# A change to a kernel

A Trainium2 kernel in raw Bass. Each change is traced through the code before it is run; then its result is given, and at the end why.

## The inputs

From the reference program:

~~~python
D_MODEL = 1024
BATCH = 1
SEQ = 512
DEPTH = 2
GRID_W = 64
CTX_LEN = 256
HEAD_DIM = 64
A_HEADS = 8
A_KV_HEADS = 2
B_HEADS = 8
WIN_R = 8
WIN_C = 16
C_HEADS = 4
C_DK = 128
C_DV = 128
CONV_K = 5
CHUNK = 64
Q_BLOCK = 128
D_FF = 4 * D_MODEL
N_BRANCH = 3
ROPE_BASE = 10000.0
EPS = 1e-6
A_Q = A_HEADS * HEAD_DIM
A_KV = A_KV_HEADS * HEAD_DIM
B_W = B_HEADS * HEAD_DIM
C_K = C_HEADS * C_DK
C_V = C_HEADS * C_DV
BRANCH_W = A_Q
IN_SPLITS = (A_Q, A_KV, A_KV, B_W, B_W, B_W, 2 * C_K + C_V, C_V, 2 * C_HEADS, 2 * C_HEADS, N_BRANCH * D_MODEL)
IN_OFFSETS = [int(o) for o in np.cumsum(IN_SPLITS)[:-1]]
N_IN = sum(IN_SPLITS)
F32 = jnp.float32
kernel_name = 'hybrid_dit_gqa_natten_gdelta'
_drawn_inputs = setup_inputs
def setup_inputs(seed: int = 0) -> dict:
    key = jax.random.key(seed)
    ks = jax.random.split(key, 24)
    def nrm(k, shape, scale):
        return scale * jax.random.normal(k, shape, F32)
    def gain(k, shape):
        return 1.0 + 0.02 * jax.random.normal(k, shape, F32)
    dt = jnp.exp(jax.random.uniform(ks[10], (DEPTH, 2, C_HEADS), F32, math.log(1e-3), math.log(1e-1)))
    return {
        'x': nrm(ks[0], (BATCH, SEQ, D_MODEL), 1.0),
        'c': nrm(ks[1], (BATCH, D_MODEL), 1.0),
        'ctx': nrm(ks[2], (BATCH, CTX_LEN, D_MODEL), 1.0),
        'c_ctx': nrm(ks[3], (D_MODEL,), 1.0),
        'w_mod': nrm(ks[4], (DEPTH, D_MODEL, 6 * D_MODEL), 0.5 * D_MODEL ** -0.5),
        'b_mod': nrm(ks[5], (DEPTH, 6 * D_MODEL), 0.01),
        'norm_mix': gain(ks[6], (DEPTH, D_MODEL)),
        'w_in': nrm(ks[7], (DEPTH, D_MODEL, N_IN), D_MODEL ** -0.5),
        'q_norm_a': gain(ks[8], (DEPTH, HEAD_DIM)),
        'k_norm_a': gain(ks[9], (DEPTH, HEAD_DIM)),
        'rpb_b': nrm(ks[11], (DEPTH, B_HEADS, 2 * WIN_R - 1, 2 * WIN_C - 1), 0.1),
        'conv_c': nrm(ks[12], (DEPTH, CONV_K, 2 * C_K + C_V), CONV_K ** -0.5),
        'a_log_c': jnp.log(jax.random.uniform(ks[13], (DEPTH, 2, C_HEADS), F32, 1.0, 16.0)),
        'dt_bias_c': dt + jnp.log(-jnp.expm1(-dt)),
        'o_norm_c': gain(ks[14], (DEPTH, C_DV)),
        'w_branch': nrm(ks[15], (DEPTH, N_BRANCH, BRANCH_W, D_MODEL), BRANCH_W ** -0.5),
        'w_out': nrm(ks[16], (DEPTH, D_MODEL, D_MODEL), D_MODEL ** -0.5),
        'norm_ffn': gain(ks[17], (DEPTH, D_MODEL)),
        'w_ffn1': nrm(ks[18], (DEPTH, D_MODEL, D_FF), D_MODEL ** -0.5),
        'w_ffn2': nrm(ks[19], (DEPTH, D_FF, D_MODEL), D_FF ** -0.5),
        'norm_final': gain(ks[20], (D_MODEL,)),
    }
def setup_inputs(seed=0):
    import zlib
    import numpy as np
    out = dict(_drawn_inputs(seed))
    spreads = {}
    factors = {'b_mod': 2.698,
     'norm_mix': 8.0,
     'q_norm_a': 8.0,
     'k_norm_a': 8.0,
     'rpb_b': 23.861,
     'o_norm_c': 8.0,
     'norm_ffn': 4.414,
     'norm_final': 8.768}
    for name, (base, spread) in spreads.items():
        noise = np.random.default_rng([zlib.crc32(name.encode()), seed]).standard_normal(out[name].shape)
        drawn = base * np.exp(spread * noise) if base else spread * noise
        out[name] = jnp.asarray(drawn.astype(out[name].dtype))
    for name, factor in factors.items():
        out[name] = (out[name] * factor).astype(out[name].dtype)
    return out
~~~

## The kernel

This version passes the check below. Parts that the changes do not touch are left out, as marked.

~~~python
from contextlib import ExitStack
import numpy as np
import concourse.bass as bass
from concourse import mybir
F32 = mybir.dt.float32
F32R = mybir.dt.float32r
ALU = mybir.AluOpType
ACT = mybir.ActivationFunctionType
AX = mybir.AxisListType
P = 128
D = 1024
KC = D // P
LAT, CTX = 512, 256
TOK = LAT + CTX
TT, LT = TOK // P, LAT // P
DEPTH = 2
GRID_W, ROWS = 64, LAT // 64
HD = 64
A_H, A_KV, B_H, C_H = 8, 2, 8, 4
WIN_R, WIN_C = 8, 16
# ... lines 21 to 24 left out
SCALE = HD ** -0.5
O_QA, O_KA, O_VA, O_QB, O_KB, O_VB, O_QKV, O_Z, O_BETA, O_A, O_GATE = (
    int(v) for v in np.cumsum([0, 512, 128, 128, 512, 512, 512, 1536, 512, 8, 8]))
# ... lines 28 to 35 stand in the diff
    c = np.zeros((P, C_N), np.float32)
    i = np.arange(P)
    same = (i[:, None] // 64) == (i[None, :] // 64)
    c[:, C_ID:C_ID + P] = np.eye(P)
    c[:, C_ONE:C_ONE + P] = 1
    c[:, C_BLK:C_BLK + P] = same
    for m in range(0, P, 2):
        c[m + 1, C_ROT + m] = -1
# ... lines 44 to 51 stand in the diff
    pos = np.where((pair < 16)[:, None], (t // GRID_W)[None, :], (t % GRID_W)[None, :]).astype(np.float32)
    ang = pos * freq[pair % 16][:, None]
    c[:, C_COS:C_COS + LAT] = np.cos(ang)
    c[:, C_SIN:C_SIN + LAT] = np.sin(ang)
    half = i // 64
    for pat, (q0, k0) in enumerate(((2, 1), (0, 0), (6, 4))):
        col = 8 * (q0 + half) + i % 8
        c0 = np.clip(col - WIN_C // 2, 0, GRID_W - WIN_C)
# ... lines 60 to 67 left out
    def mark(self, *key, by=1):
        self.n += by
        self.book[(self.name,) + key] = self.n
        return self.sem, by
    def at(self, *key):
        if self.book["final"]:
            return self.sem, self.book[(self.name,) + key]
        return self.sem, 1
def program(nc, a, out, x_store, skew, bias_rows, z_store, book):
    book["final"] = book.get("final", False)
    with ExitStack() as ctx:
        def sb(name, shape):
            return ctx.enter_context(nc.sbuf_tensor(name, shape, F32))
# ... lines 81 to 89 left out
        cst = sb("cst", [P, C_N])
# ... lines 91 to 99 left out
        R = sb("R", [P, RN])
# ... lines 101 to 108 left out
        def r(at, *shape):
            n = int(np.prod(shape))
            v = R[:, at:at + n]
            if len(shape) == 2:
                v = v.rearrange("p (a b) -> p a b", a=shape[0])
            if len(shape) == 3:
                v = v.rearrange("p (a b c) -> p a b c", a=shape[0], b=shape[1])
            return v
        ident, ones, blk, rot = (cst[:, c:c + P] for c in (C_ID, C_ONE, C_BLK, C_ROT))
        oC, oA, oB = r(0, 4, TOK), r(3072, 4, TOK), r(6144, 4, TOK)
        S0 = 9216
# ... lines 120 to 122 left out
        xT = r(XT0, KC, TOK)
        fin_T = r(0, KC, TOK)
# ... lines 125 to 132 stand in the diff
        csq, crr = r(U0 + 4096, 2, TOK), r(U0 + 6144, 2, TOK)
        vT4 = r(12288, 4, TOK)
        baT = r(9216, TOK)
        siluz, z_early = r(U0, 4, TOK), r(U0 + 9216, 4, TOK)
        osq = r(6144, TT, 512)
        bg = sb("bg", [P, TT, 16])
        gt = sb("gt", [P, TT, 8])
        gtmp = sb("gtmp", [P, TT, 8])
        gcs = sb("gcs", [P, TT, 32])
        gex = sb("gex", [P, TT, 4, 8])
        nbeta = sb("nbeta", [P, TT, 8])
# ... lines 144 to 157 left out
        mT = r(S0, KC, TOK)
        gsig = r(S0 + 6144, 2, TOK)
        prow = sb("prow", [P, P])
        craw_c = sb("craw_c", [P, 2, KC])
# ... lines 162 to 168 stand in the diff
        m_cum, m_strict, m_aq = ("UI", "LI"), ("LS", "US"), ("UI", "LI")
        def want_out(l, t):
            return l == 0 or t < LT
# ... lines 172 to 182 stand in the diff
        w_full = [ctx.enter_context(nc.semaphore(f"w_full{i}")) for i in range(NRAW)]
        params_in, cond_in, consts_in = sig("params_in"), sig("cond_in"), sig("consts_in")
# ... lines 185 to 189 left out
        act_done, dve_done, pool_done, pe_done = sig("act_done"), sig("dve_done"), sig("pool_done"), sig("pe_done")
        abc_in, out_done, skewed, z_saved, z_back = (sig(n) for n in ("abc_in", "out_done", "skewed", "z_saved", "z_back"))
# ... lines 192 to 194 left out
        def take(pe, *key):
            n = turn["n"]
            turn["n"] += 1
            book[("ps",) + key] = n
            if n >= 4:
                pe.wait_ge(ps_free[n % 4], 2 * (n // 4))
            return PS[n % 4]
        def full(*key):
            n = book.get(("ps",) + key, 0) if book["final"] else 0
            return ps_full[n % 4], n // 4 + 1
        def filled(*key):
            return ps_full[book[("ps",) + key] % 4], 1
        def pair(*key):
            return PS[book.get(("ps",) + key, 0) % 4]
        def free(*key, by=2):
            return ps_free[book.get(("ps",) + key, 0) % 4], by
        def read(*key):
            n = book.get(("ps",) + key, 0) if book["final"] else 0
            return ps_free[n % 4], 2 * (n // 4 + 1)
        def read_first(*key):
            sem, n = read(*key)
            return sem, n - 1
# ... lines 217 to 227 left out
        def cols(w, l, c0, n=P, r0=0, rn=KC):
# ... lines 229 to 301 left out
        def _(pe):
# ... lines 303 to 353 left out
            def attention(l):
# ... lines 355 to 357 left out
                for p in range(len(work) + 2):
                    if p < len(work):
# ... lines 360 to 379 left out
                        for c0, (n0, n1) in runs:
                            for u in range(2):
                                lo = HD * u
# ... lines 383 to 386 left out
                    if p >= 2:
# ... lines 388 to 400 left out
                        for b in range(nk):
                            for u in range(2):
                                c0 = HD * (hp // 2 if br == "A" else 2 * hp + u)
# ... lines 404 to 410 left out
                        last.then_inc(*pe_done.mark("O", l, p - 2))
                    if 1 <= p <= len(work):
                        br, hp, t = work[p - 1]
                        nk = key_tiles(br, t)
                        for u in range(2):
                            pe.wait_ge(*act_done.at("exp", l, p - 1, u))
                            for b in range(nk):
                                to = PS[2][:, 512 * u + P * b:512 * u + P * b + P] if b < 4 else \
                                    PS[3][:, 256 * u + P * (b - 4):256 * u + P * (b - 4) + P]
# ... lines 420 to 425 stand in the diff
                    pe.wait_ge(*act_done.at("sq", l, which, k))
                    for t0, t1 in ((0, LAT), (LAT, TOK))[:1 if ntok == LAT else 2]:
                        last = mm(ps[:, t0:t1], ones, sq_n[:, k % 2, t0:t1], start=(k == 0), stop=(k == KC - 1))
                    if k < KC - 1:
                        last.then_inc(*pe_done.mark("ss", l, which, k))
                last.then_inc(*filled("ss", l, which))
            pe.wait_ge(*consts_in.at())
            for l in range(DEPTH):
# ... lines 434 to 454 left out
                for p in range(15):
# ... lines 456 to 471 left out
                    if p == 4:
# ... lines 473 to 483 left out
                        last.then_inc(*filled("gc", l))
                    if p >= 3 and c_order[p - 3] < 8:
# ... lines 486 to 490 left out
                        last.then_inc(*filled("css", l, j))
                    if 5 <= p < 9:
                        turn_values(("ktok", l, p - 5), kT[:, p - 5, :], dve_done.at("l2", l, p - 1), ktok)
                    if 6 <= p < 10:
                        turn_values(("vtok", l, p - 6), vT4[:, p - 6, :], act_done.at("silu", l, p + 2), vtok)
                gate_project(l, 3)
# ... lines 497 to 547 stand in the diff
                            turned = mod_steps.get((s, i))
# ... lines 549 to 552 left out
                    for d in range(2):
                        pe.wait_ge(*pool_done.at("kbe", l, s, d))
# ... lines 555 to 594 stand in the diff
                for t in range(TT if l == 0 else LT):
                    pe.wait_ge(*dve_done.at("onrm", l))
                    ps = take(pe, "oT", l, t)
                    for h in range(C_H):
                        last = tr(ps[:, h * P:h * P + P], Otok[:, t, h * P:h * P + P], ident)
                    last.then_inc(*filled("oT", l, t))
# ... lines 601 to 732 left out
        def _(act):
            A = nc.scalar.activation
# ... lines 735 to 778 left out
            for l in range(DEPTH):
# ... lines 780 to 803 left out
                for p in range(15):
# ... lines 805 to 830 left out
                    if p >= 3 and c_order[p - 3] < 8:
                        j = c_order[p - 3]
                        act.wait_ge(*full("css", l, j))
                        if j not in (4, 5):
                            act.wait_ge(*dve_done.at("l2", l, c_order[c_order.index(j) - 2] if j > 5 or j in (2, 3) else 6 + j))
# ... lines 836 to 842 left out
                act.dma_start(z_store[:, :, 0:nt], z_early[:, :, 0:nt]).then_inc(*z_saved.mark(l, by=16))
                act.wait_ge(*read("gc", l))
                A(gex[:, :, 0, :], gcs[:, :, 0:8], ACT.Exp).then_inc(*act_done.mark("gex0", l))
                A(gex[:, :, 2:4, :].rearrange("p t a b -> p t (a b)"), gcs[:, :, 16:32], ACT.Exp)\
# ... lines 847 to 885 stand in the diff
                for j in range(6):
# ... lines 887 to 889 left out
                    A(qk[:, j, 0:n], pair("qk", l, j)[:, 0:n], ACT.Copy).then_inc(*free("qk", l, j))
# ... lines 891 to 896 left out
                A(vraw[:, 0, :], pair("vaT", l)[:, 0:TOK], ACT.Copy).then_inc(*free("vaT", l))
# ... lines 898 to 900 left out
                for j in range(6):
# ... lines 902 to 909 left out
                    for x in (2 * j, 2 * j + 1):
# ... lines 911 to 913 left out
                        if x < 8:
                            act.wait_ge(*full(name, l, m))
                            dst, sc = (qB, kB)[x // 4][:, m, :], (SCALE, 1.0)[x // 4]
# ... lines 917 to 972 left out
        def _(dve):
            V = nc.vector
# ... lines 975 to 1060 left out
            for l in range(DEPTH):
# ... lines 1062 to 1101 left out
                for p in range(15):
                    if p < 12:
# ... lines 1104 to 1107 left out
                        for q in range(CONV):
                            tap = pcol[:, R_CONV + 12 * q + j:R_CONV + 12 * q + j + 1]
                            if q == 0:
                                ins = V.tensor_scalar(cacc[:, j % 2, 0:W], craw[:, j % 2, 0:W], tap, None, ALU.mult)
                            else:
                                dve.wait_ge(*dve_done.at("tap", l, j, q - 1))
                                ins = V.scalar_tensor_tensor(out=cacc[:, j % 2, 0:W], in0=craw[:, j % 2, q:q + W],
# ... lines 1115 to 1120 left out
                        V.tensor_copy(gcs[:, :, :], pair("gc", l)[:, 0:32 * TT].rearrange("p (t n) -> p t n", t=TT))\
                            .then_inc(*free("gc", l))
                    if p >= 3 and c_order[p - 3] < 8:
# ... lines 1124 to 1128 left out
                        V.scalar_tensor_tensor(out=x, in0=x, scalar=float(P) ** -0.5 if j < 4 else 1.0,
                                               in1=crr[:, j % 2, :], op0=ALU.mult, op1=ALU.mult)\
                            .then_inc(*dve_done.mark("l2", l, j))
# ... lines 1132 to 1137 left out
                dve.wait_ge(*read("gc", l))
# ... lines 1139 to 1141 left out
                V.tensor_tensor(gex[:, :, 0, :], gex[:, :, 0, :], bg[:, :, 0:8], ALU.mult)\
                    .then_inc(*dve_done.mark("gb", l))
# ... lines 1144 to 1182 stand in the diff
                                modulation_columns(*turned)
                            turned = mod_steps.get((s, i))
                            if turned:
                                modulation(*turned)
# ... lines 1187 to 1208 stand in the diff
                to = TT if l == 0 else LT
                dve.wait_ge(*pool_done.at("osq", l))
                V.tensor_reduce(small[:, 0:4 * to], osq[:, 0:to, :].rearrange("p t (h n) -> p (t h) n", h=C_H), AX.X,
                                ALU.add).then_inc(*dve_done.mark("oss", l))
# ... lines 1213 to 1216 left out
                V.tensor_tensor(ov, ov, along(small[:, 32:32 + 4 * to]), ALU.mult).then_inc(*dve_done.mark("onrm", l))
# ... lines 1218 to 1302 left out
        def _(pool):
# ... lines 1304 to 1345 left out
            for l in range(DEPTH):
# ... lines 1347 to 1367 left out
                if l == 0:
                    for c in range(8):
                        pool.dma_start(skew[:, :, c, :, :].rearrange("l h k e -> (l h) k e"),
                                       a["rpb_b"][:, :, :, 7 - c:31 - c].rearrange("l h k e -> (l h) k e"))\
                            .then_inc(*skewed.mark("columns", by=16))
                    pool.wait_ge(*skewed.at("columns"))
                    for rr in range(8):
# ... lines 1375 to 1425 stand in the diff
                        if s == TT - 1:
# ... lines 1427 to 1433 stand in the diff
                    pool.wait_ge(*read("so", l, 2 * TT - 1, d))
                G.tensor_tensor(osq[:, 0:to, :], Otok[:, 0:to, :], Otok[:, 0:to, :], ALU.mult)\
                    .then_inc(*pool_done.mark("osq", l))
# ... lines 1437 to 1530 left out
~~~

## The check

Each version is built for the chip and then run in the instruction-level simulator with its race detector on. The run must end, and the outputs must be finite and agree with the reference within bounds. A version can fail by a data race, a semaphore race, a deadlock, NaN or inf, wrong values, a read of memory that it has not written, or a refusal by the build. The simulator fills memory that was never written with NaN and refuses most reads of bytes that still belong to an earlier tile. The race detector takes semaphore waits and drains, with what follows from them, as order. Queue order serves between TensorE's matmuls and transposes, except in the row-tile case below; on another engine it does not order a compute instruction's write after an earlier compute instruction's read, whatever the distance. It also counts as data races, when nothing orders them, two engines on one PSUM bank and 32-partition quadrant, reads included; two matmuls from different row tiles of one tiling mode into one bank and quadrant; and two Pool instructions in which different Q7 cores both read or both write the same 16 partitions, the cores being counted from each operand's start partition. A wait on an engine's compute instruction covers its earlier compute instructions. Most reads of SBUF or PSUM bytes last written under another tensor's name are refused, padding included.

## Change 1, to the kernel above

~~~diff
--- before.py
+++ after.py
@@ -28,8 +28,9 @@
 SLOT = KC * P
 NRAW, NSPL = 3, 3
 GF = 4
-C_ID, C_ONE, C_BLK, C_ROT, C_UI, C_LI, C_US, C_LS, C_COS, C_SIN, C_MASK = (
-    int(v) for v in np.cumsum([0, P, P, P, P, P, P, P, P, LAT, LAT]))
+HALF = P // 2
+C_ID, C_ONE, C_BLK, C_ROT, C_UI, C_LI, C_TRI, C_IDH, C_COS, C_SIN, C_MASK = (
+    int(v) for v in np.cumsum([0, P, P, P, P, P, P, 4 * HALF, HALF, LAT, LAT]))
 C_N = C_MASK + 3 * 32
 R_BMOD, R_MIX, R_FFN, R_CONV, R_ONORM, R_QN, R_KN, R_FIN = 0, 48, 56, 64, 124, 125, 126, 127
 def constants():
@@ -44,8 +45,10 @@
         c[m, C_ROT + m + 1] = 1
     c[:, C_UI:C_UI + P] = same & (i[:, None] <= i[None, :])
     c[:, C_LI:C_LI + P] = same & (i[:, None] >= i[None, :])
-    c[:, C_US:C_US + P] = same & (i[:, None] < i[None, :])
-    c[:, C_LS:C_LS + P] = same & (i[:, None] > i[None, :])
+    row, col = (i % HALF)[:, None], np.arange(HALF)[None, :]
+    for n, tri in enumerate((row <= col, row >= col, row < col, row > col)):
+        c[:, C_TRI + HALF * n:C_TRI + HALF * n + HALF] = tri
+    c[:, C_IDH:C_IDH + HALF] = row == col
     t = np.arange(LAT)
     freq = (10000.0 ** (-np.arange(0, HD // 2, 2, dtype=np.float32) / np.float32(HD // 2))).astype(np.float32)
     pair = (i % HD) // 2
@@ -125,8 +128,11 @@
         qT, kT = r(0, 4, TOK), r(3072, 4, TOK)
         ktok, vtok, Otok = r(6144, TT, 512), r(9216, TT, 512), r(12288, TT, 512)
         U0 = 15360
-        rbuf, ebuf, wbuf, pbuf, p2buf, tbuf, xbuf, aqbuf, qdbuf, vbbuf = (
-            [r(U0 + (2 * b + d) * 512, 4, P) for d in range(2)] for b in range(10))
+        qdbuf = [[r(U0 + 5120 * d + 512 * b, 2, 4, HALF) for d in range(2)] for b in range(2)]
+        kbuf, vnbuf, vbbuf = ([r(U0 + 5120 * d + at, 4, P) for d in range(2)] for at in (1024, 2048, 4608))
+        cdbuf = [r(U0 + 5120 * d + 1536, 2, 4, HALF) for d in range(2)]
+        rbuf, wbuf, pbuf, p2buf, tbuf, t2buf, xbuf, aqbuf = (
+            [r(U0 + 5120 * d + at, 4, HALF) for d in range(2)] for at in range(2560, 4608, 256))
         state = r(U0 + 10240, 2, 8, P)
         craw = r(U0, 2, TOK + 8)
         cacc = r(U0 + 2048, 2, TOK + 8)
@@ -162,7 +168,8 @@
         mrow = sb("mrow", [P, P])
         orec = mrow
         tiles = ([4, 5, 0, 1, 2, 3], [5, 4, 3, 2, 1, 0])
-        masks = {k: cst[:, c:c + P] for k, c in (("UI", C_UI), ("LI", C_LI), ("US", C_US), ("LS", C_LS))}
+        masks = {k: cst[:, C_TRI + HALF * n:C_TRI + HALF * n + HALF] for n, k in enumerate(("UI", "LI", "US", "LS"))}
+        ident_half = cst[:, C_IDH:C_IDH + HALF]
         NG = FF // P // GF
         later_mods = [(0, cb) for cb in range(4, 12)] + [(1, cb) for cb in range(12)]
         mod_steps = {(4 * n // 3 // 5, 4 * n // 3 % 5): m for n, m in enumerate(later_mods)}
@@ -172,11 +179,11 @@
         def flat(v):
             return v.rearrange("p a b -> p (a b)")
         def over_heads(v):
-            return v.unsqueeze(1).to_broadcast([P, C_H, P])
+            return v.unsqueeze(1).to_broadcast([P, C_H, HALF])
         def along(v, n=P):
             return v.unsqueeze(2).to_broadcast([v.shape[0], v.shape[1], n])
         def power(d, i):
-            one, two = (pbuf[d], tbuf[d]), (p2buf[d], rbuf[d])
+            one, two = (pbuf[d], tbuf[d]), (p2buf[d], t2buf[d])
             return (*one, *two) if i % 2 == 0 else (*two, *one)
         ps_full = [ctx.enter_context(nc.semaphore(f"ps_full{i}")) for i in range(4)]
         ps_free = [ctx.enter_context(nc.semaphore(f"ps_free{i}")) for i in range(4)]
@@ -420,6 +427,35 @@
                                 last = tr(to, prob[br][(p - 1) % 2][:, u, b * P:b * P + P], ident)
                             last.then_inc(*pe_done.mark("T", l, p - 1, u))
                 pe.wait_ge(*dve_done.at("o", l, len(work) - 1))
+            def halves(out, left, right):
+                for h in range(C_H):
+                    for lo in (0, HALF):
+                        last = mm(out[lo:lo + HALF, h * HALF:h * HALF + HALF], left[lo:lo + HALF, h, :],
+                                  right[lo:lo + HALF, h, :], start=True, stop=True)
+                return last
+            def delta_decays(l, s, d):
+                pe.wait_ge(*pool_done.at("R", l, s, d))
+                ps = take(pe, "bc", l, s, d)
+                rows = [flat(rbuf[d])[lo:lo + HALF, :] for lo in (0, HALF)]
+                for c, lo in enumerate((0, HALF)):
+                    mm(ps[:, 512 * c:512 * c + 256], ones[lo:lo + HALF, :], rows[c], start=True, stop=True)
+                for c, lo in enumerate((0, HALF)):
+                    last = mm(ps[lo:lo + HALF, 256:512], ones[lo:lo + HALF, 0:HALF], rows[c], start=True, stop=True)
+                last.then_inc(*filled("bc", l, s, d))
+            def key_products(ps, right, t):
+                for h in range(C_H):
+                    for lo in (0, HALF):
+                        c0 = t * P + lo
+                        last = mm(ps[lo:lo + HALF, h * HALF:h * HALF + HALF], kT[:, h, c0:c0 + HALF],
+                                  right[:, h, c0:c0 + HALF], start=True, stop=True)
+                return last
+            def delta_keys(l, s, d):
+                key_products(take(pe, "G", l, s, d), kT, tiles[d][s]).then_inc(*filled("G", l, s, d))
+            def delta_queries(l, s, d):
+                key_products(take(pe, "Q", l, s, d), qT, tiles[d][s]).then_inc(*filled("Q", l, s, d))
+            def delta_turned(l, s, d):
+                pe.wait_ge(*dve_done.at("A", l, s, d))
+                halves(take(pe, "AT", l, s, d), pbuf[d], over_heads(ident_half)).then_inc(*filled("AT", l, s, d))
             def norm(l, which, ntok):
                 ps = take(pe, "ss", l, which)
                 for k in range(KC):
@@ -497,51 +533,27 @@
                 pe.wait_ge(*read("ktok", l, 3))
                 for s in range(TT):
                     for d in range(2):
-                        t = tiles[d][s]
-                        pe.wait_ge(*pool_done.at("R", l, s, d))
-                        ps = take(pe, "bc", l, s, d)
-                        mm(ps[:, 0:512], ones, flat(rbuf[d]), start=True, stop=True).then_inc(*filled("bc", l, s, d))
-                        ps = take(pe, "G", l, s, d)
-                        for h in range(C_H):
-                            kk = kT[:, h, t * P:t * P + P]
-                            last = mm(ps[:, h * P:h * P + P], kk, kk, start=True, stop=True)
-                        last.then_inc(*filled("G", l, s, d))
+                        delta_decays(l, s, d)
+                        delta_keys(l, s, d)
                     for d in range(2):
-                        t = tiles[d][s]
-                        ps = take(pe, "Q", l, s, d)
-                        for h in range(C_H):
-                            last = mm(ps[:, h * P:h * P + P], kT[:, h, t * P:t * P + P], qT[:, h, t * P:t * P + P],
-                                      start=True, stop=True)
-                        last.then_inc(*filled("Q", l, s, d))
+                        delta_queries(l, s, d)
                     for d in range(2):
-                        pe.wait_ge(*dve_done.at("A", l, s, d))
-                        ps = take(pe, "AT", l, s, d)
-                        for h in range(C_H):
-                            last = tr(ps[:, h * P:h * P + P], pbuf[d][:, h, :], ident)
-                        last.then_inc(*filled("AT", l, s, d))
+                        delta_turned(l, s, d)
                     turned = None
                     for i in range(5):
                         for d in range(2):
                             src, srcT, dst, dstT = power(d, i)
                             pe.wait_ge(*(read("pw", l, s, d, i - 1) if i else read("AT", l, s, d)))
                             ps = take(pe, "pw", l, s, d, i)
-                            for h in range(C_H):
-                                last = mm(ps[:, h * P:h * P + P], srcT[:, h, :], src[:, h, :], start=True, stop=True)
+                            last = halves(ps, srcT, src)
+                            if i < 4:
+                                last = halves(ps[:, 512:768], src, srcT)
                             last.then_inc(*filled("pw", l, s, d, i))
                         for d in range(2):
                             src, srcT, dst, dstT = power(d, i)
-                            if i < 4:
-                                pe.wait_ge(*read_first("pw", l, s, d, i))
-                                for h in range(C_H):
-                                    last = tr(pair("pw", l, s, d, i)[:, 512 + h * P:512 + h * P + P], dst[:, h, :], ident)
-                                last.then_inc(*pe_done.mark("pwT", l, s, d, i))
-                            else:
-                                pe.wait_ge(*read("pw", l, s, d, i))
+                            pe.wait_ge(*read("pw", l, s, d, i))
                             pe.wait_ge(*(read("X", l, s, d, i - 1) if i else dve_done.at("X0", l, s, d)))
-                            ps = take(pe, "X", l, s, d, i)
-                            for h in range(C_H):
-                                last = mm(ps[:, h * P:h * P + P], dst[:, h, :], xbuf[d][:, h, :], start=True, stop=True)
-                            last.then_inc(*filled("X", l, s, d, i))
+                            halves(take(pe, "X", l, s, d, i), dst, xbuf[d]).then_inc(*filled("X", l, s, d, i))
                         if l == 0:
                             if turned:
                                 modulation_columns(*turned)
@@ -555,40 +567,55 @@
                         pe.wait_ge(*read("X", l, s, d, 4))
                         ps = take(pe, "kcd", l, s, d)
                         for h in range(C_H):
-                            last = mm(ps[:, h * P:h * P + P], wbuf[d][:, h, :], xbuf[d][:, h, :], start=True, stop=True)
+                            for c, lo in enumerate((0, HALF)):
+                                c0 = 512 * c + h * HALF
+                                last = mm(ps[:, c0:c0 + HALF], kbuf[d][lo:lo + HALF, h, :], xbuf[d][lo:lo + HALF, h, :],
+                                          start=True, stop=True)
                         last.then_inc(*filled("kcd", l, s, d))
                     for c in range(2):
+                        n = 2 * s + c
+                        S = state[:, n % 2, :, :]
+                        chunk = (c, 1 - c)
+                        at = [HALF * cc for cc in chunk]
                         for d in range(2):
-                            t, cc, n = tiles[d][s], (c if d == 0 else 1 - c), 2 * s + c
-                            lo, hi = 64 * cc, 64 * cc + 64
-                            S = state[:, n % 2, :, :]
                             if c == 0:
                                 pe.wait_ge(*read("kcd", l, s, d))
                                 pe.wait_ge(*pool_done.at("vb", l, s, d))
-                            pe.wait_ge(*(read("so", l, n - 1, d) if n else dve_done.at("S0", l)))
-                            ps = take(pe, "vn", l, n, d)
-                            for h in range(C_H):
-                                o = ps[:, h * P:h * P + P]
-                                mm(o, ebuf[d][:, h, :], S[:, 4 * d + h, :], start=True, stop=False)
-                                last = mm(o, xbuf[d][:, h, :], vbbuf[d][:, h, :], start=False, stop=True)
-                            last.then_inc(*filled("vn", l, n, d))
+                            pe.wait_ge(*(read_first("so", l, n - 1, d) if n else dve_done.at("S0", l)))
+                        new = [take(pe, "vn", l, n, d) for d in range(2)]
+                        for h in range(C_H):
+                            o = [new[d][at[d]:at[d] + HALF, h * P:h * P + P] for d in range(2)]
+                            for d in range(2):
+                                mm(o[d], cdbuf[d][:, chunk[d], h, :], S[:, 4 * d + h, :], start=True, stop=False)
+                            for d in range(2):
+                                ins = mm(o[d], xbuf[d][at[d]:at[d] + HALF, h, :], vbbuf[d][at[d]:at[d] + HALF, h, :],
+                                         start=False, stop=True)
+                                if h == C_H - 1:
+                                    ins.then_inc(*filled("vn", l, n, d))
                         for d in range(2):
-                            t, cc, n = tiles[d][s], (c if d == 0 else 1 - c), 2 * s + c
-                            lo, hi = 64 * cc, 64 * cc + 64
-                            S = state[:, n % 2, :, :]
                             pe.wait_ge(*read("vn", l, n, d))
                             pe.wait_ge(*pool_done.at("kd", l, s, d))
-                            pe.wait_ge(*pool_done.at("AQ", l, s, d))
-                            ps = take(pe, "so", l, n, d)
+                        so = [take(pe, "so", l, n, d) for d in range(2)]
+                        out_wanted = want_out(l, tiles[0][s])
+                        for h in range(C_H):
+                            for d in range(2):
+                                ins = mm(so[d][:, h * P:h * P + P], kbuf[d][at[d]:at[d] + HALF, h, :],
+                                         vnbuf[d][at[d]:at[d] + HALF, h, :], start=True, stop=True)
+                                if h == C_H - 1:
+                                    ins.then_inc(*(pe_done.mark("S", l, n, d, 0) if out_wanted else filled("so", l, n, d)))
+                        if out_wanted:
+                            for d in range(2):
+                                pe.wait_ge(*pool_done.at("AQ", l, s, d))
+                                pe.wait_ge(*pool_done.at("qd", l, s, d))
                             for h in range(C_H):
-                                vn = tbuf[d][lo:hi, h, :]
-                                last = mm(ps[:, h * P:h * P + P], pbuf[d][lo:hi, h, :], vn, start=True, stop=True)
-                            if want_out(l, t):
-                                for h in range(C_H):
-                                    o = ps[:, 512 + h * P:512 + h * P + P]
-                                    mm(o, qdbuf[d][:, h, :], S[:, 4 * d + h, :], start=True, stop=False)
-                                    last = mm(o, aqbuf[d][:, h, :], tbuf[d][:, h, :], start=False, stop=True)
-                            last.then_inc(*filled("so", l, n, d))
+                                o = [so[d][at[d]:at[d] + HALF, 512 + h * P:512 + h * P + P] for d in range(2)]
+                                for d in range(2):
+                                    mm(o[d], qdbuf[s % 2][d][:, chunk[d], h, :], S[:, 4 * d + h, :], start=True, stop=False)
+                                for d in range(2):
+                                    ins = mm(o[d], aqbuf[d][at[d]:at[d] + HALF, h, :], vnbuf[d][at[d]:at[d] + HALF, h, :],
+                                             start=False, stop=True)
+                                    if h == C_H - 1:
+                                        ins.then_inc(*filled("so", l, n, d))
                 for m in range(4):
                     project(("qk", l, m), weights(pe, l, "qa", m), TOK if l == 0 else LAT)
                     slot_read(l, "qa", m, "qk", l, m)
@@ -847,39 +874,47 @@
                     .then_inc(*act_done.mark("gex2", l))
                 act.wait_ge(*dve_done.at("gdiff", l))
                 A(gex[:, :, 1, :], gtmp[:, :, :], ACT.Exp).then_inc(*act_done.mark("gex1", l))
+                def delta_decays(l, s, d):
+                    act.wait_ge(*full("bc", l, s, d))
+                    A(qdbuf[s % 2][d].rearrange("p c h n -> p c (h n)"),
+                      pair("bc", l, s, d)[:, :].rearrange("p (c n) -> p c n", c=2)[:, :, 0:256], ACT.Exp)\
+                        .then_inc(*free("bc", l, s, d, by=1))
+                    act.wait_ge(*read("bc", l, s, d))
+                    A(flat(wbuf[d]), flat(wbuf[d]), ACT.Abs).then_inc(*act_done.mark("abs", l, s, d))
+                    act.wait_ge(*act_done.at("abs", l, s, d))
+                    A(flat(wbuf[d]), flat(wbuf[d]), ACT.Exp, scale=-1.0).then_inc(*act_done.mark("W", l, s, d))
+                def delta_queries(l, s, d):
+                    if s == 0:
+                        act.wait_ge(*z_saved.at(l))
+                    act.wait_ge(*full("Q", l, s, d))
+                    A(flat(aqbuf[d]), pair("Q", l, s, d)[:, 0:256], ACT.Copy).then_inc(*free("Q", l, s, d))
+                def delta_turned(l, s, d):
+                    act.wait_ge(*full("AT", l, s, d))
+                    A(flat(tbuf[d]), pair("AT", l, s, d)[:, 0:256], ACT.Copy).then_inc(*free("AT", l, s, d))
                 for s in range(TT):
                     for d in range(2):
-                        act.wait_ge(*full("bc", l, s, d))
-                        if s:
-                            act.wait_ge(*full("vn", l, 2 * s - 1, d))
-                        A(flat(ebuf[d]), pair("bc", l, s, d)[:, 0:512], ACT.Exp).then_inc(*free("bc", l, s, d, by=1))
-                        act.wait_ge(*read("bc", l, s, d))
-                        A(flat(wbuf[d]), flat(wbuf[d]), ACT.Abs).then_inc(*act_done.mark("abs", l, s, d))
-                        act.wait_ge(*act_done.at("abs", l, s, d))
-                        A(flat(wbuf[d]), flat(wbuf[d]), ACT.Exp, scale=-1.0).then_inc(*act_done.mark("W", l, s, d))
+                        delta_decays(l, s, d)
                     for d in range(2):
-                        act.wait_ge(*full("Q", l, s, d))
-                        A(flat(aqbuf[d]), pair("Q", l, s, d)[:, 0:512], ACT.Copy).then_inc(*free("Q", l, s, d))
+                        delta_queries(l, s, d)
                     for d in range(2):
-                        act.wait_ge(*full("AT", l, s, d))
-                        A(flat(tbuf[d]), pair("AT", l, s, d)[:, 0:512], ACT.Copy).then_inc(*free("AT", l, s, d))
+                        delta_turned(l, s, d)
                     for i in range(5):
                         for d in range(2):
                             act.wait_ge(*full("pw", l, s, d, i))
                             if i == 0:
                                 act.wait_ge(*dve_done.at("A", l, s, d))
-                            A(flat(power(d, i)[2]), pair("pw", l, s, d, i)[:, 0:512], ACT.Copy)\
+                            A(flat(power(d, i)[2]), pair("pw", l, s, d, i)[:, 0:256], ACT.Copy)\
                                 .then_inc(*free("pw", l, s, d, i, by=1 if i < 4 else 2))
                     for d in range(2):
                         act.wait_ge(*full("kcd", l, s, d))
-                        act.wait_ge(*pool_done.at("qd", l, s, d))
-                        A(flat(ebuf[d]), pair("kcd", l, s, d)[:, 0:512], ACT.Copy, scale=-1.0)\
+                        A(cdbuf[d].rearrange("p c h n -> p c (h n)"),
+                          pair("kcd", l, s, d)[:, :].rearrange("p (c n) -> p c n", c=2)[:, :, 0:256], ACT.Copy, scale=-1.0)\
                             .then_inc(*free("kcd", l, s, d))
                     for c in range(2):
                         for d in range(2):
                             n, lo = 2 * s + c, 64 * (c if d == 0 else 1 - c)
                             act.wait_ge(*full("vn", l, n, d))
-                            A(flat(tbuf[d])[lo:lo + 64, :], pair("vn", l, n, d)[lo:lo + 64, 0:512], ACT.Copy)\
+                            A(flat(vnbuf[d])[lo:lo + 64, :], pair("vn", l, n, d)[lo:lo + 64, 0:512], ACT.Copy)\
                                 .then_inc(*free("vn", l, n, d))
                             if s == TT - 1 and 2 * c + d < 3:
                                 high(l, "qa", 2 * c + d, ahead=0)
@@ -1144,39 +1179,43 @@
                 dve.wait_ge(*z_saved.at(l))
                 V.memset(state[:, 0, :, :], 0.0).then_inc(*dve_done.mark("S0", l))
                 seen = set()
+                def delta_decays(l, s, d):
+                    dve.wait_ge(*full("bc", l, s, d))
+                    if s:
+                        dve.wait_ge(*pool_done.at("QW", l, s - 1, d))
+                    V.tensor_tensor(wbuf[d], pair("bc", l, s, d)[:, 256:512].rearrange("p (h n) -> p h n", h=C_H),
+                                    along(gcs[:, tiles[d][s], 4 * d:4 * d + 4], HALF), ALU.subtract)\
+                        .then_inc(*free("bc", l, s, d, by=1))
+                def delta_keys(l, s, d):
+                    dve.wait_ge(*act_done.at("W", l, s, d))
+                    dve.wait_ge(*full("G", l, s, d))
+                    V.tensor_tensor(flat(pbuf[d]), pair("G", l, s, d)[:, 0:256], flat(wbuf[d]), ALU.mult)\
+                        .then_inc(*free("G", l, s, d))
+                    dve.wait_ge(*read("G", l, s, d))
+                    dve.wait_ge(*pool_done.at("MB", l, s, d))
+                    V.tensor_tensor(pbuf[d], pbuf[d], p2buf[d], ALU.mult).then_inc(*dve_done.mark("A", l, s, d))
+                def delta_turned(l, s, d):
+                    dve.wait_ge(*read("AT", l, s, d))
+                    if s:
+                        dve.wait_ge(*full("vn", l, 2 * s - 1, d))
+                    V.tensor_tensor(xbuf[d], tbuf[d], over_heads(ident_half), ALU.add)\
+                        .then_inc(*dve_done.mark("X0", l, s, d))
                 for s in range(TT):
                     turned = None
                     for d in range(2):
-                        t = tiles[d][s]
-                        dve.wait_ge(*read_first("bc", l, s, d))
-                        if s:
-                            dve.wait_ge(*full("kcd", l, s - 1, d))
-                        V.tensor_tensor(wbuf[d], pair("bc", l, s, d)[:, 0:512].rearrange("p (h n) -> p h n", h=C_H),
-                                        along(gcs[:, t, 4 * d:4 * d + 4]), ALU.subtract)\
-                            .then_inc(*free("bc", l, s, d, by=1))
+                        delta_decays(l, s, d)
                     for d in range(2):
-                        t = tiles[d][s]
-                        dve.wait_ge(*act_done.at("W", l, s, d))
-                        dve.wait_ge(*full("G", l, s, d))
-                        if s:
-                            dve.wait_ge(*full("so", l, 2 * s - 1, d))
-                        ps = pair("G", l, s, d)
-                        V.tensor_tensor(flat(pbuf[d]), ps[:, 0:512], flat(wbuf[d]), ALU.mult)\
-                            .then_inc(*free("G", l, s, d))
-                        dve.wait_ge(*read("G", l, s, d))
-                        dve.wait_ge(*pool_done.at("MB", l, s, d))
-                        V.tensor_tensor(pbuf[d], pbuf[d], p2buf[d], ALU.mult).then_inc(*dve_done.mark("A", l, s, d))
+                        delta_keys(l, s, d)
                     for d in range(2):
-                        dve.wait_ge(*read("AT", l, s, d))
-                        V.tensor_tensor(xbuf[d], tbuf[d], over_heads(ident), ALU.add).then_inc(*dve_done.mark("X0", l, s, d))
+                        delta_turned(l, s, d)
                     for i in range(5):
                         for d in range(2):
                             if i < 4:
-                                dve.wait_ge(*pe_done.at("pwT", l, s, d, i))
-                                V.tensor_copy(flat(power(d, i)[3]), pair("pw", l, s, d, i)[:, 512:1024])\
+                                dve.wait_ge(*full("pw", l, s, d, i))
+                                V.tensor_copy(flat(power(d, i)[3]), pair("pw", l, s, d, i)[:, 512:768])\
                                     .then_inc(*free("pw", l, s, d, i, by=1))
                             dve.wait_ge(*full("X", l, s, d, i))
-                            V.tensor_tensor(flat(xbuf[d]), pair("X", l, s, d, i)[:, 0:512], flat(xbuf[d]), ALU.add)\
+                            V.tensor_tensor(flat(xbuf[d]), pair("X", l, s, d, i)[:, 0:256], flat(xbuf[d]), ALU.add)\
                                 .then_inc(*free("X", l, s, d, i))
                         if l == 0:
                             if turned:
@@ -1187,22 +1226,25 @@
                     if turned:
                         modulation_columns(*turned)
                     for c in range(2):
+                        n = 2 * s + c
+                        out_wanted = want_out(l, tiles[0][s])
                         for d in range(2):
-                            t, cc, n = tiles[d][s], (c if d == 0 else 1 - c), 2 * s + c
-                            lo = 64 * cc
-                            ps = pair("so", l, n, d)
-                            dve.wait_ge(*full("so", l, n, d))
-                            if want_out(l, t):
-                                o = Otok[lo:lo + 64, t, :]
-                                if (t, cc) in seen:
-                                    V.tensor_tensor(o, ps[lo:lo + 64, 512:1024], o, ALU.add).then_inc(*free("so", l, n, d, by=1))
-                                else:
-                                    V.tensor_copy(o, ps[lo:lo + 64, 512:1024]).then_inc(*free("so", l, n, d, by=1))
-                                seen.add((t, cc))
+                            dve.wait_ge(*(pe_done.at("S", l, n, d, 0) if out_wanted else full("so", l, n, d)))
                             dve.wait_ge(*pool_done.at("Sdec", l, n, d))
                             S1 = state[:, (n + 1) % 2, 4 * d:4 * d + 4, :].rearrange("p a b -> p (a b)")
-                            V.tensor_tensor(S1, ps[:, 0:512], S1, ALU.add)\
-                                .then_inc(*free("so", l, n, d, by=1 if want_out(l, t) else 2))
+                            V.tensor_tensor(S1, pair("so", l, n, d)[:, 0:512], S1, ALU.add)\
+                                .then_inc(*free("so", l, n, d, by=1 if out_wanted else 2))
+                        for d in range(2):
+                            t, cc = tiles[d][s], (c if d == 0 else 1 - c)
+                            if out_wanted:
+                                lo = 64 * cc
+                                o, new = Otok[lo:lo + 64, t, :], pair("so", l, n, d)[lo:lo + 64, 512:1024]
+                                dve.wait_ge(*full("so", l, n, d))
+                                if (t, cc) in seen:
+                                    V.tensor_tensor(o, new, o, ALU.add).then_inc(*free("so", l, n, d, by=1))
+                                else:
+                                    V.tensor_copy(o, new).then_inc(*free("so", l, n, d, by=1))
+                                seen.add((t, cc))
                 if l == 0:
                     for ll, w in ((0, 1), (1, 0), (1, 1)):
                         norm_gain(ll, w)
@@ -1375,51 +1417,65 @@
                         pool.dma_start(bias_rows[:, :, 8 * rr:8 * rr + 8, :, :].rearrange("l h c k e -> (l h) c (k e)"),
                                        skew[:, :, :, 7 - rr:15 - rr, :].rearrange("l h c k e -> (l h) c (k e)"))\
                             .then_inc(*skewed.mark("rows", by=16))
+                def delta_masks(l, s, d):
+                    t = tiles[d][s]
+                    if s == 0:
+                        pool.wait_ge(*read("gc", l))
+                        pool.wait_ge(*dve_done.at("nbeta", l))
+                        pool.wait_ge(*dve_done.at("l2", l, 3))
+                    if s:
+                        pool.wait_ge(*full("bc", l, s - 1, d))
+                    G.tensor_tensor(rbuf[d], over_heads(masks[m_cum[d]]), along(gt[:, t, 4 * d:4 * d + 4], HALF), ALU.mult)\
+                        .then_inc(*pool_done.mark("R", l, s, d))
+                    if s:
+                        pool.wait_ge(*full("X", l, s - 1, d, 4))
+                    G.tensor_tensor(p2buf[d], over_heads(masks[m_strict[d]]), along(nbeta[:, t, 4 * d:4 * d + 4], HALF),
+                                    ALU.mult).then_inc(*pool_done.mark("MB", l, s, d))
+                def delta_queries(l, s, d):
+                    t = tiles[d][s]
+                    pool.wait_ge(*read("bc", l, s, d))
+                    G.tensor_tensor(qdbuf[s % 2][d], qT[:, :, t * P:t * P + P].rearrange("p h (c n) -> p c h n", c=2),
+                                    qdbuf[s % 2][d], ALU.mult).then_inc(*pool_done.mark("qd", l, s, d))
+                    pool.wait_ge(*read("Q", l, s, d))
+                    pool.wait_ge(*act_done.at("W", l, s, d))
+                    G.tensor_tensor(aqbuf[d], aqbuf[d], wbuf[d], ALU.mult).then_inc(*pool_done.mark("QW", l, s, d))
+                    pool.wait_ge(*pool_done.at("QW", l, s, d))
+                    G.tensor_tensor(aqbuf[d], aqbuf[d], over_heads(masks[m_aq[d]]), ALU.mult)\
+                        .then_inc(*pool_done.mark("AQ", l, s, d))
+                def delta_keys(l, s, d):
+                    t = tiles[d][s]
+                    if s == 0:
+                        pool.wait_ge(*read("vtok", l, 3))
+                        pool.wait_ge(*read("ktok", l, 3))
+                        pool.wait_ge(*dve_done.at("gb", l))
+                        pool.wait_ge(*z_saved.at(l))
+                    if s:
+                        pool.wait_ge(*full("so", l, 2 * s - 1, d))
+                    G.tensor_tensor(kbuf[d], ktok[:, t, :].rearrange("p (h n) -> p h n", h=C_H),
+                                    along(gex[:, t, 0, 4 * d:4 * d + 4]), ALU.mult)\
+                        .then_inc(*pool_done.mark("kbe", l, s, d))
+                    G.tensor_tensor(vbbuf[d], vtok[:, t, :].rearrange("p (h n) -> p h n", h=C_H),
+                                    along(bg[:, t, 4 * d:4 * d + 4]), ALU.mult).then_inc(*pool_done.mark("vb", l, s, d))
                 for s in range(TT):
                     for d in range(2):
-                        t = tiles[d][s]
-                        if s == 0:
-                            pool.wait_ge(*read("gc", l))
-                            pool.wait_ge(*dve_done.at("nbeta", l))
-                            pool.wait_ge(*dve_done.at("l2", l, 3))
-                            pool.wait_ge(*read("vtok", l, 3))
-                            pool.wait_ge(*read("ktok", l, 3))
-                        if s:
-                            pool.wait_ge(*full("so", l, 2 * s - 1, d))
-                        G.tensor_tensor(rbuf[d], over_heads(masks[m_cum[d]]), along(gt[:, t, 4 * d:4 * d + 4]), ALU.mult)\
-                            .then_inc(*pool_done.mark("R", l, s, d))
-                        G.tensor_tensor(p2buf[d], over_heads(masks[m_strict[d]]), along(nbeta[:, t, 4 * d:4 * d + 4]),
-                                        ALU.mult).then_inc(*pool_done.mark("MB", l, s, d))
-                        if s == 0:
-                            pool.wait_ge(*z_saved.at(l))
-                        G.tensor_tensor(vbbuf[d], vtok[:, t, :].rearrange("p (h n) -> p h n", h=C_H),
-                                        along(bg[:, t, 4 * d:4 * d + 4]), ALU.mult).then_inc(*pool_done.mark("vb", l, s, d))
+                        delta_masks(l, s, d)
+                    for d in range(2):
+                        delta_queries(l, s, d)
+                    for d in range(2):
+                        delta_keys(l, s, d)
                     for d in range(2):
                         t = tiles[d][s]
-                        pool.wait_ge(*read("bc", l, s, d))
-                        G.tensor_tensor(qdbuf[d], qT[:, :, t * P:t * P + P], ebuf[d], ALU.mult)\
-                            .then_inc(*pool_done.mark("qd", l, s, d))
-                        pool.wait_ge(*read("Q", l, s, d))
-                        G.tensor_tensor(aqbuf[d], aqbuf[d], wbuf[d], ALU.mult).then_inc(*pool_done.mark("QW", l, s, d))
-                        pool.wait_ge(*pool_done.at("QW", l, s, d))
-                        G.tensor_tensor(aqbuf[d], aqbuf[d], over_heads(masks[m_aq[d]]), ALU.mult)\
-                            .then_inc(*pool_done.mark("AQ", l, s, d))
-                        pool.wait_ge(*read("G", l, s, d))
-                        pool.wait_ge(*dve_done.at("gb", l))
-                        G.tensor_tensor(wbuf[d], ktok[:, t, :].rearrange("p (h n) -> p h n", h=C_H),
-                                        along(gex[:, t, 0, 4 * d:4 * d + 4]), ALU.mult)\
-                            .then_inc(*pool_done.mark("kbe", l, s, d))
-                    for d in range(2):
-                        t = tiles[d][s]
-                        pool.wait_ge(*full("pw", l, s, d, 4))
+                        pool.wait_ge(*full("kcd", l, s, d))
                         pool.wait_ge(*act_done.at("gex1", l))
-                        G.tensor_tensor(pbuf[d], ktok[:, t, :].rearrange("p (h n) -> p h n", h=C_H),
+                        G.tensor_tensor(kbuf[d], ktok[:, t, :].rearrange("p (h n) -> p h n", h=C_H),
                                         along(gex[:, t, 1, 4 * d:4 * d + 4]), ALU.mult)\
                             .then_inc(*pool_done.mark("kd", l, s, d))
                     for c in range(2):
                         for d in range(2):
                             t, cc, n = tiles[d][s], (c if d == 0 else 1 - c), 2 * s + c
-                            pool.wait_ge(*(read("so", l, n - 1, d) if n else dve_done.at("S0", l)))
+                            if n:
+                                pool.wait_ge(*full("so", l, n - 1, d))
+                            pool.wait_ge(*(read_first("so", l, n - 1, d) if n else dve_done.at("S0", l)))
                             G.tensor_tensor(state[:, (n + 1) % 2, 4 * d:4 * d + 4, :], state[:, n % 2, 4 * d:4 * d + 4, :],
                                             along(gex[:, t, 2 + cc, 4 * d:4 * d + 4]), ALU.mult)\
                                 .then_inc(*pool_done.mark("Sdec", l, n, d))
@@ -1427,7 +1483,7 @@
                             for i in ((0,), (1, 2))[c]:
                                 split(l, "qa", i)
                 for d in range(2):
-                    pool.wait_ge(*full("vn", l, 2 * TT - 1, d))
+                    pool.wait_ge(*full("so", l, 2 * TT - 1, d))
                 pool.dma_start(siluz[:, :, 0:nt], z_store[:, :, 0:nt]).then_inc(*z_back.mark(l, by=16))
                 to = TT if l == 0 else LT
                 for d in range(2):
~~~

### Trace

1. Hunks in order.
- Constants: C_US and C_LS give way to C_TRI (4×64 columns) and C_IDH (64); `cst` grows by 64 columns.
- Buffers: repacked per direction in 5120-element blocks from U0. New are kbuf, vnbuf, cdbuf, t2buf and a double qdbuf; ebuf goes.
- `masks` and `over_heads` are now 64 wide; `ident_half` is new; `power` uses t2buf.
- PE helpers: `halves`, `delta_decays`, `key_products`, `delta_turned`, with half-tile matmuls at lo = 0 and 64.
- PE loop: the "pwT" transposes become a second `halves` into columns 512:768.
- PE tail: "kcd" is split over two banks, "vn" and "so" are interleaved over d, and there is a new mark "S".
- ACT: the copies of "Q", "AT" and "pw" are 256 wide; new targets are qdbuf, cdbuf, vnbuf. The waits on `full("vn")` and "qd" go, and a `z_saved` wait is added.
- DVE: the "bc" read moves to columns 256:512 and its wait changes from `read_first("bc")` to `full("bc")`. The state add now comes before the Otok update.
- Pool: regrouped, with kbuf written twice per step. The last wait becomes `full("so")`.

2. Layout, offsets within a block: qdbuf 0 and 512, kbuf 1024–1536, cdbuf 1536–2048, vnbuf 2048–2560, eight 256-element buffers from 2560 to 4608 (`range(2560, 4608, 256)` gives 8 values for 8 names), vbbuf 4608–5120. Two blocks end at U0+10240, where `state` begins. Nothing overlaps.

3. PSUM geometry. The definition of PS is left out. The passing code writes `ps[:, 0:512]` with one matmul and uses `[:, 512:1024]` of the same pair, so in fp32 each pair spans two banks: columns 0:512 are bank A and 512:1024 are bank B. The Trainium skill, page "PSUM — Partial Sum Buffer", gives 512 fp32 values per bank.

4. The "bc" matmuls, s=0, d=0. `rows[c]` is `flat(rbuf[d])[lo:lo+64, :]`, shape [64, 256].
- c=0: `ps[:, 0:256]`, operands on partitions 0–63, output on 128 partitions of bank A.
- c=1: `ps[:, 512:768]`, operands on partitions 64–127, output in bank B. The row tiles differ and so do the banks.
- Second loop, c=0: `ps[0:64, 256:512]`, bank A, quadrants 0–1, row tile 0.
- Second loop, c=1: `ps[64:128, 256:512]`, bank A, quadrants 2–3, row tile 64.

Do two row tiles meet in one bank and quadrant? The first matmul (64 rows by 128 columns, row tile 0) and the last (64 by 64, row tile 64) both write bank A, quadrants 2–3. Their tile shapes differ, and the check counts only row tiles of one tiling mode. Within each shape the banks or quadrants are disjoint. This stays a lesser suspicion.

5. The readers of "bc". ACT runs `act.wait_ge(*full("bc", l, s, d))`, then Exp of `pair("bc")[:, :].rearrange("p (c n) -> p c n", c=2)[:, :, 0:256]`. That reads columns 0:256 of bank A and 512:768 of bank B, on all 128 partitions, and increments ps_free by 1. DVE runs `dve.wait_ge(*full("bc", l, s, d))`, then `tensor_tensor` of `pair("bc")[:, 256:512]`. That reads bank A on all 128 partitions and increments ps_free by 1. Both engines read bank A in all four quadrants.

6. Is one read ordered after the other? The old DVE line was `dve.wait_ge(*read_first("bc", l, s, d))`, met at ps_free = 2(n//4+1)−1, which only ACT's increment could give. It is replaced by `full`, the same ps_full value that ACT waits on. The remaining orderings, at l=0, s=0, d=0:
- ACT before DVE would need DVE to wait on something after ACT's Exp. DVE's printed waits before the read are "gc", `z_saved` and `full("bc")`. The "QW" wait applies only when s > 0, and it refers to step s−1. All of these concern events earlier than this Exp.
- DVE before ACT would need ACT to wait on DVE's subtract before the Exp. ACT's waits are `dve_done.at("gdiff")`, which is earlier, and `full("bc")`. The line `act.wait_ge(*read("bc", l, s, d))` stands after the Exp.
- A few DVE lines before the memset are left out. None can wait on this Exp through `act_done`, since the Exp signals only ps_free. A wait on a later ACT mark such as "abs" would deadlock, because that mark needs DVE's subtract.

The same page of the Trainium skill states that a ScalarE read with a VectorE read on one bank and quadrant collides even on disjoint columns, and the check counts reads. The two reads are unordered at the first "bc" and at every later (s, d). This is a PSUM bank conflict.

7. `read("bc")` needs both increments, so their order does not matter for ACT's Abs or Pool's "qd". No `read_first("bc")` remains, and no semaphore fault arises here.

8. "pw" for i < 4. ACT reads 0:256 (bank A) and DVE reads 512:768 (bank B), both after `full("pw")`, so the banks differ. In `halves`, lo=0 writes quadrants 0–1 and lo=64 writes quadrants 2–3, so the row tiles stay apart. PE waits on `read("pw")`, which needs both increments.

9. "kcd". c=0 uses rows 0–63 into bank A and c=1 uses rows 64–127 into bank B. ACT is the only reader and frees by 2. Pool's "kd" overwrite of kbuf follows `full("kcd")`, which closes the write-after-read.

10. "vn". `o[d]` accumulates a 128-row matmul with `start=True` and a 64-row matmul at rows `at[d]`, one head closed before the next opens. The two d use different pairs, and each pair sees one 64-row tile only. The takes kcd0, kcd1, vn0, vn1, so0, so1 are consecutive mod 4. At c=1, vn0 reuses the slot of vn0 at c=0, already read, so no slot cycle forms.

11. "so". DVE's state add reads bank A after "S" while PE writes bank B, so the banks differ. Both frees come from DVE with the state add first, so `read_first("so")` means the state add. Pool's Sdec overwrites `state[(n+1)%2]`, which PE read at n−1, and `full("so", n-1)` covers that. A 64-row "so" matmul lands in bank A of a reused pair only after the `take` wait.

12. Dropped waits on ACT. The Exp into `qdbuf[s % 2]` follows `full("bc", s)`, which PE signals after all "so" matmuls of earlier steps, so the PE reads are covered. The cdbuf write follows `full("kcd", s)`, later than the "vn" reads of s−1. The first writes into U0 over crr are covered through Pool's wait on "l2" 3, and the z_early region from U0+9216 (aqbuf[1] at 9472, vbbuf[1] at 9728, xbuf[1] at 9216) is covered by `z_saved` waits on ACT, Pool and DVE.

13. Pool's rbuf write follows `full("bc", s-1)`. Its p2buf write follows `full("X", s-1, d, 4)`, and at i=4 `dst` is p2buf, so that is its last reader. DVE's wbuf write follows "QW" of s−1, the last Pool read.

14. Weighing. The unordered ScalarE and VectorE reads of bank A of "bc" have no semaphore between them on any schedule, and they occur at l=0, s=0, d=0, the first changed work on those engines. The row-tile suspicion of step 4 would fall in the same class. The new operands printed are legal in shape and engine, so a refusal by the build is a smaller risk. The run is expected to fail with a data race on PSUM.

Verdict before the run: it fails with a data race (chance of passing: 4 in 100).

### Result

The version failed with a data race.

~~~text
PsumBankConflict: PSUM bank conflict (core 0): DVE READ(ps0) and the earlier Activation READ(ps0) both use PSUM bank 0, partitions 0-31, and nothing orders them: the earlier instruction is Activation instruction #125 and engine DVE is only synchronized with Activation instructions through #122.
Prior Instruction I-22618 : ACT Activation wait:S[ps_full0]>=14 out=[dt.float32@R_set+15360:[[27648, 128], [1, 512]]] in=[dt.float32@ps0_set:[[1024, 128], [512, 2], [1, 256]], 0, 1, 0] func=ActivationFunctionType.Exp  update:S[ps_free0]++1
Current Instruction I-26379 : DVE TensorTensor wait:S[ps_full0]>=14 out=[dt.float32@R_set+18176:[[27648, 128], [1, 256]]] in=[dt.float32@ps0_set+256:[[1024, 128], [1, 256]], dt.float32@gcs_set+128:[[192, 128], [1, 4], [0, 64]]] op=AluOpType.subtract  update:S[ps_free0]++1
~~~

## Trying a fix

Step 6 of the trace found this fault: ACT #125 (I-22618) and the DVE subtract I-26379 both wait only for `ps_full0` >= 14, and DVE knows ACT only through #122. DVE's wait in `delta_decays` must again be `read_first("bc", l, s, d)`, which only the Exp's increment of `ps_free` meets.

~~~diff
--- before.py
+++ after.py
@@ -1181,5 +1181,5 @@
                 seen = set()
                 def delta_decays(l, s, d):
-                    dve.wait_ge(*full("bc", l, s, d))
+                    dve.wait_ge(*read_first("bc", l, s, d))
                     if s:
                         dve.wait_ge(*pool_done.at("QW", l, s - 1, d))
~~~

The odd count can only come from the Exp, so DVE's read of bank A follows ACT's. DVE's own increment completes the count afterwards, and ACT's wait on `read("bc")` stands behind the Exp, so no cycle forms. The other two-reader pairs in the changed code, "pw" and "so", keep apart by bank or engine. What remains is a fault the first one hid, chiefly the 128-row and 64-row matmuls accumulating together in "vn" and "so"; passing is the likelier outcome. Chance of passing: 84 in 100.

The patched version passed the check.

The run confirms that holding DVE's subtract behind ACT's Exp closes the fault in the simulator, and that the mixed 128-row and 64-row matmuls pass its detector; the patched version was not run on a chip. "must again be" is too strong: making the Exp wait for the subtract would also order the reads. The patch cures the fault and gives up only the overlap of these two reads; the 64-wide layout stays, though no hunk was tested alone.

## Why change 1 failed

By the check and the Trainium skill, page "PSUM — Partial Sum Buffer", two engines on one bank and quadrant collide, read against read and on disjoint columns included. Before the change both engines also read that bank, but DVE's `read_first("bc", l, s, d)` kept it behind ACT's increment. By that page a chip would be harmed when the reads overlap: it raises `PSUM_COLLISION` and readers mostly get wrong data (not run on a chip).

The trace in hindsight. Steps 5 and 6 decided it, and their conclusion holds. The lists of waits in step 6 are incomplete: the printed code before the reads also has DVE wait on "tap", and ACT on "css", "l2" and `read("gc", l)`. These too concern earlier events and order neither read after the other. Step 3 inferred the pair's shape with PS left out; the message's row of 1024 confirms it. Step 6 reasoned around unprinted DVE lines. The row-tile doubt of step 4 is settled for the checker only: the patched version keeps those matmuls; on a chip, not run.

To carry over. When a change rearranges PSUM columns or swaps a `read_first` wait for `full`, map each engine's reads and writes to their bank and quadrant. Where two engines access the same one, even at disjoint columns or only to read, check that a semaphore wait, direct or through a chain of waits, orders one access after the other.
